# A change to a kernel

A Trainium2 kernel in Tile. Each change is traced through the code before it is run; then its result is given, and at the end why.

## The inputs

From the reference program:

~~~python
D_MODEL = 1024
BATCH = 1
SEQ = 512
DEPTH = 1
ATTN_HEAD_DIM = 64
ATTN_Q_HEADS = 16
ATTN_KV_HEADS = 2
ATTN_GROUP = ATTN_Q_HEADS // ATTN_KV_HEADS
ATTN_WIDTH = ATTN_Q_HEADS * ATTN_HEAD_DIM
ATTN_KV_WIDTH = ATTN_KV_HEADS * ATTN_HEAD_DIM
WINDOW = 128
ATTN_BLOCK = 128
HGRN_EXPAND = 128
HGRN_HEADS = D_MODEL // HGRN_EXPAND
HGRN_K = HGRN_EXPAND
HGRN_V = D_MODEL // HGRN_HEADS
HGRN_KEY_WIDTH = HGRN_HEADS * HGRN_K
HGRN_WIDTH = HGRN_HEADS * HGRN_V
CHUNK = 64
FFN_HIDDEN = -(-(8 * D_MODEL) // (3 * 256)) * 256
EPS = 1e-6
NEG_INF = -1e30
IN_SPLITS = (ATTN_WIDTH, ATTN_KV_WIDTH, ATTN_KV_WIDTH,
             HGRN_KEY_WIDTH, HGRN_KEY_WIDTH, HGRN_WIDTH, HGRN_WIDTH,
             D_MODEL, D_MODEL)
IN_WIDTH = sum(IN_SPLITS)
kernel_name = "hybrid_swa_sink_hgrn2_gated_block"
_drawn_inputs = setup_inputs
def setup_inputs(seed: int = 0) -> dict:
    key = jax.random.key(seed)
    ks = jax.random.split(key, 20)
    D, F = D_MODEL, FFN_HIDDEN
    nrm = lambda k, shape, fan_in: jax.random.normal(k, shape, jnp.float32) * fan_in ** -0.5
    gain = lambda k, shape: 1.0 + 0.05 * jax.random.normal(k, shape, jnp.float32)
    return {
        "x": jax.random.normal(ks[0], (BATCH, SEQ, D), jnp.float32),
        "norm_mix_g": gain(ks[1], (DEPTH, D)),
        "w_in": nrm(ks[2], (DEPTH, D, IN_WIDTH), D),
        "b_in": 0.01 * jax.random.normal(ks[3], (DEPTH, IN_WIDTH), jnp.float32),
        "attn_sinks": 0.5 * jax.random.normal(ks[4], (DEPTH, ATTN_Q_HEADS), jnp.float32),
        "hgrn_lb_logits": gain(ks[5], (DEPTH + 1, HGRN_KEY_WIDTH)),
        "hgrn_norm_g": gain(ks[6], (DEPTH, HGRN_WIDTH)),
        "w_branch_attn": nrm(ks[7], (DEPTH, ATTN_WIDTH, D), ATTN_WIDTH),
        "w_branch_hgrn": nrm(ks[8], (DEPTH, HGRN_WIDTH, D), HGRN_WIDTH),
        "w_out": nrm(ks[9], (DEPTH, D, D), D),
        "norm_ffn_g": gain(ks[10], (DEPTH, D)),
        "w_ffn_gate": nrm(ks[11], (DEPTH, D, F), D),
        "w_ffn_up": nrm(ks[12], (DEPTH, D, F), D),
        "w_ffn_down": nrm(ks[13], (DEPTH, F, D), F),
        "norm_final_g": gain(ks[14], (D,)),
    }
def setup_inputs(seed=0):
    import zlib
    import numpy as np
    out = dict(_drawn_inputs(seed))
    spreads = {}
    factors = {'b_in': 5.456, 'attn_sinks': 8.0, 'hgrn_lb_logits': 8.0, 'hgrn_norm_g': 3.5}
    for name, (base, spread) in spreads.items():
        noise = np.random.default_rng([zlib.crc32(name.encode()), seed]).standard_normal(out[name].shape)
        drawn = base * np.exp(spread * noise) if base else spread * noise
        out[name] = __import__('jax').numpy.asarray(drawn.astype(out[name].dtype))
    for name, factor in factors.items():
        out[name] = (out[name] * factor).astype(out[name].dtype)
    return out
~~~

## The kernel

This version passes the check below.

~~~python
from contextlib import ExitStack
import concourse.bass as bass
import concourse.tile as tile
from concourse import mybir
from concourse._compat import with_exitstack
from concourse.masks import make_identity
F32 = mybir.dt.float32
F32R = mybir.dt.float32r
U32 = mybir.dt.uint32
AF = mybir.ActivationFunctionType
ALU = mybir.AluOpType
AX = mybir.AxisListType
P = 128
S = 512
NT = S // P
D = 1024
KD = D // P
HID = 2816
NF = HID // P
EPS = 1e-6
NEG = -1e30
C_K, C_V, C_HQ, C_HF, C_HI, C_HG, C_GA, C_GB = (
    1024, 1152, 1280, 2304, 3328, 4352, 5376, 6400)
TAIL_F = 4
WARM = 28
AHEAD = 2
class Weights:
    def __init__(self, nc, pool, units):
        self.nc, self.pool = nc, pool
        self.units = units
        self.raw = {}
        self.grans = []
        for u, (kind, *_rest) in enumerate(units):
            self.grans += [(u, kind, 0), (u, kind, 1)]
        self.ready = {}
        self.done = 0
        self.pos = 0
    def load(self, u):
        if u >= len(self.units) or u in self.raw:
            return
        kind, w, c0 = self.units[u]
        t = self.pool.tile([P, 2048], F32, tag="raw", bufs=2, name=f"raw{u}")
        if kind == "f":
            self.nc.sync.dma_start(
                t.rearrange("p (f n) -> p f n", f=2),
                w[c0 * P:(c0 + 2) * P, :].rearrange("(f p) n -> p f n", p=P))
        else:
            self.nc.sync.dma_start(
                t.rearrange("p (k n) -> p k n", k=KD),
                w[:, c0:c0 + 256].rearrange("(k p) n -> p k n", p=P))
        self.raw[u] = t
    def load_half(self, u, half):
        kind, w, c0 = self.units[u]
        if u not in self.raw:
            self.raw[u] = self.pool.tile([P, 2048], F32, tag="raw", bufs=2, name=f"raw{u}")
        self.nc.sync.dma_start(
            self.raw[u].rearrange("p (k n) -> p k n", k=KD)[:, :, half * P:half * P + P],
            w[:, c0 + half * P:c0 + half * P + P].rearrange("(k p) n -> p k n", p=P))
    def split(self, i, pool=None, bufs=3, high=None, low=None):
        u, kind, half = self.grans[i]
        self.load(u)
        if u:
            self.load(u + 1)
        nc, raw = self.nc, self.raw[u]
        if kind == "c":
            src = raw.rearrange("p (k n) -> p k n", k=KD)[:, :, half * P:(half + 1) * P]
            shape = dict(k=KD)
        else:
            n = 256 if kind == "k" else 1024
            src = raw[:, half * 1024:(half + 1) * 1024].rearrange("p (k n) -> p k n", n=n)
            shape = dict(n=n)
        pool = pool or self.pool
        h = pool.tile([P, 1024], F32R, tag="wh", bufs=bufs, name=f"wh{i}")
        l = pool.tile([P, 1024], F32R, tag="wl", bufs=bufs, name=f"wl{i}")
        hv = h.rearrange("p (k n) -> p k n", **shape)
        lv = l.rearrange("p (k n) -> p k n", **shape)
        if high is None:
            nc.scalar.activation(hv, src, AF.Copy)
        else:
            high.tensor_copy(hv, src)
        (low or nc.vector).tensor_tensor(lv, src, hv.bitcast(F32), ALU.subtract)
        self.ready[i] = (hv, lv)
        self.done = i + 1
    def get(self, limit=None):
        i = self.pos
        self.pos += 1
        last = min(i + AHEAD, len(self.grans) - 1 if limit is None else limit)
        while self.done <= last:
            self.split(self.done)
        return self.ready.pop(i)
@with_exitstack
def block_kernel(ctx: ExitStack, tc: tile.TileContext, x, norm_mix_g, w_in, b_in,
                 attn_sinks, hgrn_lb_logits, hgrn_norm_g, w_branch_attn, w_branch_hgrn,
                 w_out, norm_ffn_g, w_ffn_gate, w_ffn_up, w_ffn_down, norm_final_g, out):
    nc = tc.nc
    dve, pool_e, pe = nc.vector, nc.gpsimd, nc.tensor
    tables = dict(last=None)
    def act(out_, in_, func, **kw):
        if func not in (AF.Sigmoid, AF.Exp, AF.Ln):
            return nc.scalar.activation(out_, in_, func, **kw)
        if tables["last"] is None:
            ins = nc.scalar.activation(out_, in_, func, **kw)
        else:
            with tc.issue_after(tables["last"]):
                ins = nc.scalar.activation(out_, in_, func, **kw)
        tables["last"] = getattr(ins, "ins", ins)
        return ins
    tt, stt = dve.tensor_tensor, dve.scalar_tensor_tensor
    x2, out2 = x[0], out[0]
    w_in, w_ba, w_bh, w_out = w_in[0], w_branch_attn[0], w_branch_hgrn[0], w_out[0]
    w_g, w_u, w_d = w_ffn_gate[0], w_ffn_up[0], w_ffn_down[0]
    def newpool(name, side, space=None):
        kw = dict(space=space) if space is not None else {}
        kw["reuse_waits"] = "tile"
        return tc.alloc_tile_pool(name=name, bufs=1, side=side, **kw)
    units = [("c", w_in, C_K), ("c", w_in, 0)]
    for p in range(1, 4):
        units += [("c", w_in, 256 * p), ("c", w_in, C_GA + 256 * (p - 1))]
    units += [("c", w_in, C_GA + 768)]
    for p in range(4):
        units += [("k", w_in, C_HI + 256 * p), ("c", w_in, C_HF + 256 * p),
                  ("c", w_in, C_HQ + 256 * p), ("c", w_in, C_HG + 256 * p)]
    for p in range(4):
        units += [("c", w_ba, 256 * p)]
    for p in range(4):
        units += [("c", w_in, C_GB + 256 * p), ("c", w_bh, 256 * p)]
    units += [("k", w_out, 256 * p) for p in range(4)]
    for p in range(NF // 2):
        units += [("c", w_g, 256 * p), ("c", w_u, 256 * p)]
    units += [("f", w_d, 2 * p) for p in range(NF // 2)]
    cst = newpool("cst", "left")
    wpool = newpool("w", "left")
    upool = newpool("u", "left")
    W = Weights(nc, wpool, units)
    ident = cst.tile([P, P], F32, name="ident")
    make_identity(nc, ident)
    ones = cst.tile([P, P], F32, name="ones")
    dve.memset(ones, 1.0)
    neghalf = cst.tile([P, 16], F32, name="neghalf")
    dve.memset(neghalf, -0.5)
    low = cst.tile([P, P], F32, name="low")
    pool_e.affine_select(low, ones, pattern=[[-1, P]], compare_op=ALU.is_ge, fill=0.0,
                         base=0, channel_multiplier=1)
    up = cst.tile([P, P], F32, name="up")
    pool_e.affine_select(up, ones, pattern=[[1, P]], compare_op=ALU.is_ge, fill=0.0,
                         base=0, channel_multiplier=-1)
    reset = cst.tile([P, S], F32, name="reset")
    dve.memset(reset, 1.0)
    dve.memset(reset.rearrange("p (a b) -> p a b", b=64)[:, :, 0:1], 0.0)
    low_m = low.bitcast(U32).unsqueeze(1).broadcast_to([P, NT, P])
    up_m = up.bitcast(U32).unsqueeze(1).broadcast_to([P, NT, P])
    spool = newpool("start", "right")
    psum = newpool("ps", "left", bass.MemoryType.PSUM)
    def ps1(shape, name):
        return psum.tile(shape, F32, tag="s1", bufs=3, name=name)
    def ps2(shape, name):
        return psum.tile(shape, F32, tag="s2", bufs=1, name=name)
    def psb(shape, name):
        return psum.tile(shape, F32, tag="big", bufs=3, name=name)
    xt = spool.tile([P, NT, D], F32, name="xt")
    rows = spool.tile([90, P], F32, name="rows")
    grow = spool.tile([8, P], F32, name="grow")
    def asrows(v):
        return v.rearrange("a (r c) -> (a r) c", c=P)
    def load_x(t):
        nc.sync.dma_start(xt[:, t, :], x2[t * P:(t + 1) * P, :])
    nc.scalar.dma_start(grow, asrows(norm_mix_g))
    load_x(0)
    load_x(1)
    W.load_half(0, 0)
    load_x(2)
    W.load_half(0, 1)
    load_x(3)
    W.load_half(1, 0)
    W.load_half(1, 1)
    nc.sync.dma_start(rows[0:58, :], asrows(b_in))
    nc.sync.dma_start(rows[58:66, :], asrows(norm_ffn_g))
    nc.sync.dma_start(rows[66:74, :], asrows(hgrn_norm_g))
    nc.sync.dma_start(rows[74:90, :], asrows(hgrn_lb_logits))
    sinks = cst.tile([P, 16], F32, name="sinks")
    nc.sync.dma_start(sinks, attn_sinks.broadcast_to([P, 16]))
    hib = cst.tile([P, D], F32, name="hib")
    nc.sync.dma_start(hib, b_in[0:1, C_HI:C_HI + D].broadcast_to([P, D]))
    pg = psb([P, P], "pg")
    for _ in range(WARM):
        pe.transpose(pg, ident, ident)
    prm = cst.tile([P, 90], F32, name="prm")
    g_mix = cst.tile([P, 8], F32, name="g_mix")
    uh = upool.tile([P, KD, S], F32R, name="uh")
    ul = upool.tile([P, KD, S], F32R, name="ul")
    def rms_scale(dst, ssq, n, tmp):
        dve.tensor_scalar(tmp, ssq, 1.0 / n, EPS, ALU.mult, ALU.add)
        pool_e.tensor_tensor(dst, tmp, neghalf[:, 0:tmp.shape[-1]], ALU.pow)
    def row_broadcast(dst, col, sp):
        diag = sp.tile([P, NT, P], F32, tag="diag", name="diag")
        for t in range(NT):
            dve.tensor_scalar(diag[:, t, :], ident, col[:, t:t + 1], None, ALU.mult)
        ps = ps1([P, S], "ps_bc")
        pe.matmul(ps, ones, diag.rearrange("p t c -> p (t c)"), start=True, stop=True)
        dve.tensor_copy(dst, ps)
    ssq = spool.tile([P, NT], F32, name="ssq")
    rstd = spool.tile([P, NT], F32, name="rstd")
    def normalize(t):
        junk = spool.tile([P, D], F32, tag="junk", bufs=2, name="junk")
        act(junk, xt[:, t, :], AF.Square, accum_out=ssq[:, t:t + 1])
        rms_scale(rstd[:, t:t + 1], ssq[:, t:t + 1], D, ssq[:, t:t + 1])
        dve.tensor_scalar(xt[:, t, :], xt[:, t, :], rstd[:, t:t + 1], None, ALU.mult)
    def transposed(half):
        xa = ps2([P, 4, 256], "xa")
        xb = [ps1([P, 2, 256], "xb") for _ in range(2)]
        views = [xa[:, j, :] for j in range(4)]
        views += [xb[j // 2][:, j % 2, :] for j in range(4)]
        for t2 in range(2):
            t = 2 * half + t2
            if half == 0:
                normalize(t)
            for j in range(KD):
                pe.transpose(views[j][:, t2 * P:t2 * P + P], xt[:, t, j * P:(j + 1) * P],
                             ident)
        return views
    def split_u(half, views):
        hs = slice(half * 256, half * 256 + 256)
        for j in range(KD):
            act(uh[:, j, hs], views[j], AF.Copy, scale=g_mix[:, j:j + 1])
            stt(ul[:, j, hs], views[j], g_mix[:, j:j + 1], uh.bitcast(F32)[:, j, hs],
                ALU.mult, ALU.subtract)
    def project_half(ps, w, half):
        (wh, wl), hs = w, slice(half * 256, half * 256 + 256)
        for k in range(KD):
            pe.matmul(ps[:, hs], wh[:, k, :], uh[:, k, hs], start=k == 0, stop=False)
            pe.matmul(ps[:, hs], wh[:, k, :], ul[:, k, hs], start=False, stop=False)
        for k in range(KD):
            pe.matmul(ps[:, hs], wl[:, k, :], uh[:, k, hs], start=False, stop=k == KD - 1)
    pe.transpose(pg[:, 0:8], grow, ident[0:8, 0:8])
    act(g_mix, pg[:, 0:8], AF.Copy)
    views = transposed(0)
    W.split(0)
    split_u(0, views)
    W.split(1, high=dve, low=pool_e)
    for t in (2, 3):
        normalize(t)
    views = transposed(1)
    psk, psv0 = psb([P, S], "ps_k"), psb([P, S], "ps_v")
    w0, w1 = W.get(limit=1), W.get(limit=1)
    project_half(psk, w0, 0)
    project_half(psv0, w1, 0)
    split_u(1, views)
    W.split(2, low=pool_e)
    w2 = W.get(limit=2)
    psq0 = psb([P, S], "ps_q0")
    project_half(psq0, w2, 0)
    project_half(psk, w0, 1)
    project_half(psv0, w1, 1)
    project_half(psq0, w2, 1)
    pp = ps1([P, 90], "pp")
    pe.transpose(pp, rows, ident[0:90, 0:90])
    dve.tensor_copy(prm, pp)
    g_ffn, g_hn, lg0, lg1 = prm[:, 58:66], prm[:, 66:74], prm[:, 74:82], prm[:, 82:90]
    sink8 = cst.tile([P, 16], F32, name="sink8")
    dve.tensor_scalar(sink8, sinks, 8.0, None, ALU.mult)
    spool.release()
    gpool = newpool("gates", "left")
    ypool = newpool("y", "right")
    h1 = newpool("h1", "right")
    ap = newpool("attn", "right")
    m1 = gpool.tile([P, KD, S], F32, name="m1")
    yh = ypool.tile([P, KD, S], F32R, tag="h", name="yh")
    yl = ypool.tile([P, KD, S], F32R, tag="l", name="yl")
    lb = cst.tile([P, 8], F32, name="lb")
    omlb = cst.tile([P, 8], F32, name="omlb")
    nhfb = cst.tile([P, 8], F32, name="nhfb")
    def lower_bounds():
        lmx = h1.tile([P, 8], F32, name="lmx")
        le = h1.tile([P, 16], F32, name="le")
        lsum = h1.tile([P, 8], F32, name="lsum")
        tt(lmx, lg0, lg1, ALU.max)
        tt(le[:, 0:8], lg0, lmx, ALU.subtract)
        tt(le[:, 8:16], lg1, lmx, ALU.subtract)
        act(le, le, AF.Exp)
        tt(lsum, le[:, 0:8], le[:, 8:16], ALU.add)
        dve.reciprocal(lsum, lsum)
        tt(lb, le[:, 0:8], lsum, ALU.mult)
        dve.tensor_scalar(omlb, lb, -1.0, 1.0, ALU.mult, ALU.add)
        dve.tensor_scalar(nhfb, prm[:, C_HF // P:C_HF // P + 8], -1.0, None, ALU.mult)
    def bias(col):
        return prm[:, col // P:col // P + 1]
    def mm3(ps, wh, wl, ah, al):
        for k in range(KD):
            pe.matmul(ps, wh[:, k, :], ah[:, k, :], start=k == 0, stop=False)
            pe.matmul(ps, wh[:, k, :], al[:, k, :], start=False, stop=False)
            pe.matmul(ps, wl[:, k, :], ah[:, k, :], start=False, stop=k == KD - 1)
            if k in (2, 5):
                yield
    def mm3n(ps, ah, al, t, wh, wl, k0, first, last):
        ts = slice(t * P, (t + 1) * P)
        for k in range(4):
            pe.matmul(ps, ah[:, k0 + k, ts], wh[:, k, :], start=first and k == 0, stop=False)
            pe.matmul(ps, ah[:, k0 + k, ts], wl[:, k, :], start=False, stop=False)
            pe.matmul(ps, al[:, k0 + k, ts], wh[:, k, :], start=False,
                      stop=last and k == 3)
    def project(evac, ah=uh, al=ul):
        wh, wl = W.get()
        ps = psb([P, S], "ps_big")
        yield from mm3(ps, wh, wl, ah, al)
        evac(ps)
        yield
    khh = [ap.tile([P, S], F32R, name=f"khh{g}") for g in range(2)]
    kll = [ap.tile([P, S], F32R, name=f"kll{g}") for g in range(2)]
    vhl = [ap.tile([P, NT, P], F32R, name=f"vhl{g}") for g in range(2)]
    bk = bias(C_K)
    for g in range(2):
        gs = slice(g * 64, g * 64 + 64)
        for half in range(2):
            hs = slice(half * 64, half * 64 + 64)
            act(khh[g][hs], psk[gs], AF.Identity, bias=bk[gs])
        for half in range(2):
            stt(kll[g][half * 64:half * 64 + 64], psk[gs], bk[gs], khh[g].bitcast(F32)[gs],
                ALU.add, ALU.subtract)
    vT = ap.tile([P, 2, S], F32, tag="yq", bufs=1, name="vT")[:, 0, :]
    act(vT, psv0, AF.Identity, bias=bias(C_V))
    def values():
        psv = ps1([P, NT, P], "psv")
        for n in range(NT):
            pe.transpose(psv[:, n, :], vT[:, n * P:(n + 1) * P], ident)
        for g in range(2):
            gs = slice(g * 64, g * 64 + 64)
            act(vhl[g][:, :, 0:64], psv[:, :, gs], AF.Copy)
            tt(vhl[g][:, :, 64:128], psv[:, :, gs], vhl[g].bitcast(F32)[:, :, 0:64],
               ALU.subtract)
    qsts = {}
    def evac_q(c):
        def go(ps):
            bq = bias(c)
            for par in range(2):
                q = ap.tile([P, S], F32R, tag="q", bufs=8, name="qst")
                rs = slice(par * 64, par * 64 + 64)
                ot = slice(64 - par * 64, 128 - par * 64)
                act(q[rs], ps[rs], AF.Identity, bias=bq[rs])
                stt(q[ot], ps[rs], bq[rs], q.bitcast(F32)[rs], ALU.add, ALU.subtract)
                qsts[c // 64 + par] = q
        return go
    def evac_ga(j):
        def go(ps):
            act(m1[:, j, :], ps, AF.Identity, bias=bias(C_GA + P * j))
        return go
    yqs, sts, terms_of = {}, {}, {}
    def scores(i, n):
        g = i // 2
        ns = slice(n * P, (n + 1) * P)
        sc = ps2([P, 4, 256], "sc")
        for a in range(4):
            q = qsts[4 * i + a][:, ns]
            if n == 0:
                o, ks = sc[:, a, 128:256], ns
            else:
                o, ks = sc[:, a, :], slice((n - 1) * P, (n + 1) * P)
            pe.matmul(o, q, khh[g][:, ks], start=True, stop=False)
            pe.matmul(o, q, kll[g][:, ks], start=False, stop=True)
        st = ap.tile([P, 4, 129], F32, tag="S", bufs=2, name="st")
        pool_e.tensor_copy(st[:, :, 128:129], sink8[:, 4 * i:4 * i + 4].unsqueeze(2))
        if n == 0:
            pool_e.memset(st[:, :, 0:128], NEG)
        else:
            act(st[:, :, 0:128], sc[:, :, 0:128], AF.Copy)
        dve.copy_predicated(st[:, :, 0:128], low_m, sc[:, :, 128:256])
        mx = ap.tile([P, 4], F32, tag="mx", bufs=2, name="mx")
        dve.tensor_reduce(mx, st, AX.X, ALU.max)
        dve.tensor_scalar(mx, mx, -0.125, None, ALU.mult)
        sm = ap.tile([P, 4], F32, tag="sm", bufs=2, name="sm")
        for a in range(4):
            act(st[:, a, :], st[:, a, :], AF.Exp, scale=0.125, bias=mx[:, a:a + 1],
                accum_out=sm[:, a:a + 1])
        dve.reciprocal(sm, sm)
        pr = st[:, :, 0:128]
        tt(pr, pr, sm.unsqueeze(2).broadcast_to([P, 4, P]), ALU.mult)
        sts[i, n] = pr
    def probs(i, n):
        pr = sts.pop((i, n))
        pt = ps1([P, 4, P], "pt")
        for a in range(4):
            pe.transpose(pt[:, a, :], pr[:, a, :], ident)
        ph = ap.tile([P, 4, P], F32R, tag="ph", bufs=2, name="ph")
        pl = ap.tile([P, 4, P], F32R, tag="pl", bufs=2, name="pl")
        act(ph, pt, AF.Copy)
        tt(pl, pt, ph.bitcast(F32), ALU.subtract)
        if n == 0:
            terms = [(n, ph), (n, pl)]
        else:
            cur, prev = [], []
            for nm, src in (("h", ph), ("l", pl)):
                c = ap.tile([P, 4, P], F32R, tag="c" + nm, bufs=1, name="c" + nm)
                pool_e.affine_select(c, src.bitcast(F32), pattern=[[0, 4], [1, P]],
                                     compare_op=ALU.is_ge, fill=0.0, base=0,
                                     channel_multiplier=-1)
                v = ap.tile([P, 4, P], F32R, tag="v" + nm, bufs=1, name="v" + nm)
                pool_e.affine_select(v, src.bitcast(F32), pattern=[[0, 4], [-1, P]],
                                     compare_op=ALU.is_ge, fill=0.0, base=-1,
                                     channel_multiplier=1)
                cur.append((n, c))
                prev.append((n - 1, v))
            terms = cur + prev
        terms_of[i, n] = terms
    def outputs(i, n):
        g = i // 2
        ns = slice(n * P, (n + 1) * P)
        if n == 0:
            yqs[i] = ap.tile([P, 2, S], F32, tag="yq", bufs=1, name="yq")
        yq = yqs[i]
        terms = terms_of.pop((i, n))
        pv = ps1([P, 4, P], "pv")
        for j, (kb, r) in enumerate(terms):
            pe.matmul(pv, vhl[g][:, kb, :], r, start=j == 0, stop=j == len(terms) - 1)
        lo = ap.tile([64, 4, P], F32, tag="lo", bufs=1, name="lo")
        act(lo, pv[64:128], AF.Copy)
        for par in range(2):
            sel = lambda z: z.rearrange("p (m two) c -> p m two c", two=2)[:, :, par, :]
            tt(yq[par * 64:par * 64 + 64, :, ns], sel(pv[0:64]), sel(lo), ALU.add)
        if n == NT - 1:
            ks = slice(2 * i, 2 * i + 2)
            act(yh[:, ks, :], yq, AF.Copy)
            tt(yl[:, ks, :], yq, yh.bitcast(F32)[:, ks, :], ALU.subtract)
    pools = {}
    def open_hgrn():
        ap.release()
        pools["o"] = newpool("o", "left")
        pools["h"] = newpool("h2", "right")
        pools["of"] = pools["o"].tile([P, KD, S], F32, name="of")
        pools["aT"] = [pools["h"].tile([P, NT, P], F32, name=f"aT{i}") for i in range(2)]
        for a in pools["aT"]:
            pool_e.memset(a, 0.0)
    def v8(z):
        return z.rearrange("p (n c) -> p n c", c=64)
    def v42(z):
        return z.rearrange("p (s two c) -> p s two c", two=2, c=64)
    hd_state = [dict() for _ in range(8)]
    vals = {}
    def T(tag, shape=(P, S), bufs=1, pool=None):
        return (pool or pools["h"]).tile(list(shape), F32, tag=tag, bufs=bufs, name=tag)
    def evac_f(hd):
        def go(ps):
            z = hd_state[hd]
            z["sn"], z["lf"] = T("sn", bufs=2, pool=h1), T("lf", bufs=4, pool=h1)
            act(z["lf"], ps, AF.Sigmoid, bias=bias(C_HF + P * hd))
            act(z["sn"], ps, AF.Sigmoid, bias=nhfb[:, hd:hd + 1], scale=-1.0)
            dve.tensor_scalar(z["lf"], z["lf"], omlb[:, hd:hd + 1], lb[:, hd:hd + 1],
                              ALU.mult, ALU.add)
        return go
    def evac_hq(hd):
        def go(ps):
            q = hd_state[hd]["q"] = T("q", bufs=2, pool=h1)
            bq = bias(C_HQ + P * hd)
            act(q, ps, AF.Sigmoid, bias=bq)
            stt(q, ps, bq, q, ALU.add, ALU.mult)
        return go
    def evac_hg(hd):
        def go(ps):
            sg = hd_state[hd]["sg"] = T("sg", bufs=4)
            act(sg, ps, AF.Sigmoid, bias=bias(C_HG + P * hd))
            act(m1[:, hd, :], m1[:, hd, :], AF.Sigmoid)
        return go
    def values_hgrn(p):
        wa, wb = W.get(), W.get()
        v = vals[p] = T("v", (P, NT, 256), 2, h1)
        for tp in range(2):
            ps = psb([P, 2, 256], "ps_v")
            for t2 in range(2):
                t = 2 * tp + t2
                mm3n(ps[:, t2, :], uh, ul, t, *wa, 0, True, False)
                yield
                mm3n(ps[:, t2, :], uh, ul, t, *wb, 4, False, True)
                tt(v[:, t, :], ps[:, t2, :], hib[:, 256 * p:256 * p + 256], ALU.add)
                if t2:
                    yield
    def hgrn_log(hd):
        z = hd_state[hd]
        act(z["lf"], z["lf"], AF.Ln)
    def hgrn_prep(hd):
        z = hd_state[hd]
        sn, g, q = z["sn"], z["lf"], z["q"]
        om = omlb[:, hd:hd + 1]
        b = g
        dve.tensor_tensor_scan(b, reset, g, 0.0, ALU.mult, ALU.add)
        b8 = v8(b)
        d = T("d")
        tt(v8(d), b8, b8[:, :, 31:32].broadcast_to([P, 8, 64]), ALU.subtract)
        e = T("e", bufs=2)
        tt(v8(e), b8[:, :, 63:64].broadcast_to([P, 8, 64]), b8, ALU.subtract)
        E1, E2 = T("E1", bufs=2), T("E2", bufs=2)
        act(E1, d, AF.Exp)
        act(E2, d, AF.Exp, scale=-1.0)
        act(e, e, AF.Exp)
        EB = b
        act(EB, b, AF.Exp)
        dec = T("dec", (P, 8), 2)
        dve.tensor_copy(dec, v8(EB)[:, :, 63])
        dec2 = T("dec2", (P, NT), 2)
        d42 = dec.rearrange("p (s two) -> p s two", two=2)
        tt(dec2, d42[:, :, 0], d42[:, :, 1], ALU.mult)
        tt(E1, q, E1, ALU.mult)
        stt(E2, sn, om, E2, ALU.mult, ALU.mult)
        K0 = T("K0", (P, NT, 64), 2)
        QE1 = T("QE1", (P, NT, 64), 2)
        KS, QS = e, EB
        stt(K0, v42(sn)[:, :, 0, :], om, v42(e)[:, :, 0, :], ALU.mult, ALU.mult)
        stt(v42(KS)[:, :, 1, :], v42(sn)[:, :, 1, :], om, v42(e)[:, :, 1, :],
            ALU.mult, ALU.mult)
        tt(v42(KS)[:, :, 0, :], K0, d42[:, :, 1:2].broadcast_to([P, NT, 64]), ALU.mult)
        tt(QE1, v42(q)[:, :, 1, :], v42(EB)[:, :, 1, :], ALU.mult)
        tt(v42(QS)[:, :, 0, :], v42(q)[:, :, 0, :], v42(EB)[:, :, 0, :], ALU.mult)
        tt(v42(QS)[:, :, 1, :], QE1, d42[:, :, 0:1].broadcast_to([P, NT, 64]), ALU.mult)
        z.update(E1=E1, E2=E2, K0=K0, QE1=QE1, KS=KS, QS=QS, dec2=dec2)
    def hgrn_intra(hd):
        z = hd_state[hd]
        pa = ps1([P, NT, P], "pa")
        pc = ps1([P, 2, P], "pc")
        for s in range(NT):
            ss = slice(s * P, (s + 1) * P)
            pe.matmul(pa[:, s, :], z["E2"][:, ss], z["E1"][:, ss], start=True, stop=True)
        for s in range(2):
            flat = [z[n].rearrange("p s c -> p (s c)")[:, s * P:(s + 1) * P]
                    for n in ("K0", "QE1")]
            pe.matmul(pc[:, s, :], *flat, start=True, stop=True)
        A = pools["aT"][hd % 2]
        dve.copy_predicated(A, up_m, pa)
        for par in range(2):
            ps = slice(par * 64, par * 64 + 64)
            dve.tensor_copy(
                A.rearrange("p (s two) c -> p s two c", two=2)[0:64, :, par, 64:128],
                pc[ps, :, ps])
    def hgrn_keys(hd):
        z = hd_state[hd]
        pk = ps1([P, 3, P], "pk")
        for s in range(3):
            pe.transpose(pk[:, s, :], z["KS"][:, s * P:(s + 1) * P], ident)
        kT = z["kT"] = T("kT", (P, 3, P))
        act(kT, pk, AF.Copy)
    def hgrn_states(hd):
        z = hd_state[hd]
        vs = z["v"] = vals[hd // 2][:, :, (hd % 2) * P:(hd % 2) * P + P]
        pu = ps1([P, 3, P], "pu")
        for s in range(3):
            pe.matmul(pu[:, s, :], z["kT"][:, s, :], vs[:, s, :], start=True, stop=True)
        st = z["st"] = T("st", (P, 3, P))
        dve.tensor_copy(st[:, 0, :], pu[:, 0, :])
        for s in (1, 2):
            stt(st[:, s, :], st[:, s - 1, :], z["dec2"][:, s:s + 1], pu[:, s, :],
                ALU.mult, ALU.add)
    def hgrn_outputs(hd):
        z = hd_state[hd]
        A = pools["aT"][hd % 2]
        po = ps1([P, NT, P], "po")
        for s in range(NT):
            pe.matmul(po[:, s, :], A[:, s, :], z["v"][:, s, :], start=True, stop=s == 0)
            if s:
                pe.matmul(po[:, s, :], z["QS"][:, s * P:(s + 1) * P], z["st"][:, s - 1, :],
                          start=False, stop=True)
        sq = z["sq"] = T("sq", (P, NT, P))
        act(sq, po, AF.Square)
        ss4, r4 = T("ss4", (P, NT), 2), T("r4", (P, NT), 2)
        dve.tensor_reduce(ss4, sq, AX.X, ALU.add)
        rms_scale(r4, ss4, P, ss4)
        tt(sq, po, r4.unsqueeze(2).broadcast_to([P, NT, P]), ALU.mult)
    def hgrn_gate(hd):
        z = hd_state[hd]
        pt = ps1([P, NT, P], "pot")
        for s in range(NT):
            pe.transpose(pt[:, s, :], z["sq"][:, s, :], ident)
        stt(pools["of"][:, hd, :], pt.rearrange("p s c -> p (s c)"), g_hn[:, hd:hd + 1],
            z["sg"], ALU.mult, ALU.mult)
    def evac_ya(j):
        def go(ps):
            tt(m1[:, j, :], ps, m1[:, j, :], ALU.mult)
        return go
    def stream():
        evac_q(0)(psq0)
        for i in range(4):
            for a in range(2):
                if i or a:
                    yield from project(evac_q(256 * i + P * a))
            if i:
                for a in range(2):
                    yield from project(evac_ga(2 * i - 2 + a))
        for a in range(2):
            yield from project(evac_ga(6 + a))
        for p in range(4):
            yield from values_hgrn(p)
            for ev in (evac_f, evac_hq, evac_hg):
                for a in range(2):
                    yield from project(ev(2 * p + a))
        for j in range(KD):
            yield from project(evac_ya(j), yh, yl)
    beside = {}
    def at(slot, f, *args):
        beside.setdefault(slot, []).append((f, args))
    at(0, values)
    at(3, lower_bounds)
    for s in range(16):
        g0 = 3 * (1 + s)
        at(g0, scores, s // 4, s % 4)
        at(g0 + 4, probs, s // 4, s % 4)
        at(g0 + 8, outputs, s // 4, s % 4)
    at(3 * (1 + 15) + 8, open_hgrn)
    for p in range(4):
        g0 = 3 * (15 + 8 * p) + 24
        for a in range(2):
            hd = 2 * p + a
            at(g0, hgrn_log, hd)
            at(g0 + 2 * a + 1, hgrn_prep, hd)
            o = g0 + 8 + 9 * a
            for dt, f in ((0, hgrn_intra), (1, hgrn_keys), (3, hgrn_states),
                          (6, hgrn_outputs), (10, hgrn_gate)):
                at(o + dt, f, hd)
    slot = 0
    for _ in stream():
        for f, args in beside.pop(slot, ()):
            f(*args)
        slot += 1
    for s in sorted(beside):
        for f, args in beside[s]:
            f(*args)
    pools["h"].release()
    h1.release()
    ohlp = newpool("ohl", "right")
    mp = newpool("m", "right")
    oh = ohlp.tile([P, KD, S], F32R, name="oh")
    ol = ohlp.tile([P, KD, S], F32R, name="ol")
    for j in range(KD):
        act(oh[:, j, :], pools["of"][:, j, :], AF.Copy)
        tt(ol[:, j, :], pools["of"][:, j, :], oh.bitcast(F32)[:, j, :], ALU.subtract)
    def run(gen):
        for _ in gen:
            pass
    mh = ypool.tile([P, KD, S], F32R, tag="h", name="mh")
    ml = ypool.tile([P, KD, S], F32R, tag="l", name="ml")
    for p in range(4):
        sgs = []
        def evac_gb(j):
            def go(ps):
                sg = mp.tile([P, S], F32, tag="sg", bufs=3, name="sgm")
                act(sg, ps, AF.Sigmoid, bias=bias(C_GB + P * j))
                sgs.append(sg)
            return go
        def evac_yb(j, sg):
            def go(ps):
                t = mp.tile([P, S], F32, tag="mt", bufs=2, name="mt")
                tt(t, ps, sg, ALU.mult)
                tt(t, t, m1[:, j, :], ALU.add)
                act(mh[:, j, :], t, AF.Copy)
                tt(ml[:, j, :], t, mh.bitcast(F32)[:, j, :], ALU.subtract)
            return go
        for a in range(2):
            run(project(evac_gb(2 * p + a)))
        for a in range(2):
            run(project(evac_yb(2 * p + a, sgs[a]), oh, ol))
    mp.release()
    ohlp.release()
    pools["o"].release()
    gpool.release()
    upool.release()
    hpool = newpool("hn", "left")
    u2pool = newpool("u2", "left")
    rp = newpool("r", "right")
    hn = hpool.tile([P, NT, D], F32, name="hn")
    for t in range(NT):
        nc.sync.dma_start(hn[:, t, :], x2[t * P:(t + 1) * P, :])
    u2h = u2pool.tile([P, KD, S], F32R, name="u2h")
    R = u2pool.tile([P, S], F32, name="R")
    u2l = u2pool.tile([P, KD, S], F32R, name="u2l")
    sq2 = rp.tile([P, NT, 4], F32, name="sq2")
    for c in range(4):
        cs = slice(256 * c, 256 * c + 256)
        pss = [(psb if t < 2 else ps1)([P, 256], "ps_o") for t in range(NT)]
        for half in range(2):
            wh, wl = W.get()
            for t in range(NT):
                mm3n(pss[t], mh, ml, t, wh, wl, 4 * half, half == 0, half == 1)
        px = ps2([P, 2, S], "px")
        for t in range(NT):
            tt(hn[:, t, cs], pss[t], hn[:, t, cs], ALU.add)
            for jj in range(2):
                j = 2 * c + jj
                pe.transpose(px[:, jj, t * P:(t + 1) * P], hn[:, t, j * P:(j + 1) * P], ident)
            jk = rp.tile([P, 256], F32, tag="jk", bufs=2, name="jk")
            act(jk, hn[:, t, cs], AF.Square, accum_out=sq2[:, t, c:c + 1])
        for jj in range(2):
            j = 2 * c + jj
            act(u2h[:, j, :], px[:, jj, :], AF.Copy, scale=g_ffn[:, j:j + 1])
            stt(u2l[:, j, :], px[:, jj, :], g_ffn[:, j:j + 1], u2h.bitcast(F32)[:, j, :],
                ALU.mult, ALU.subtract)
    sq = rp.tile([P, NT], F32, name="sq2s")
    dve.tensor_reduce(sq, sq2, AX.X, ALU.add)
    rstd2 = u2pool.tile([P, NT], F32, name="rstd2")
    rms_scale(rstd2, sq, D, sq)
    rp.release()
    ypool.release()
    zpool = newpool("z", "right")
    fp = newpool("f", "right")
    zh = zpool.tile([P, NF, S], F32R, name="zh")
    zl = zpool.tile([P, NF, S], F32R, name="zl")
    def fproject(then=None):
        wh, wl = W.get(limit=len(W.grans) - 1 - TAIL_F)
        ps = psb([P, S], "ps_f")
        run(mm3(ps, wh, wl, u2h, u2l))
        if then:
            then()
        return ps
    for p in range(NF // 2):
        gs = []
        for a in range(2):
            zg = fp.tile([P, S], F32, tag="zg", bufs=2, name="zg")
            first = p == 0 and a == 0
            tt(zg, fproject((lambda: row_broadcast(R, rstd2, u2pool)) if first else None),
               R, ALU.mult)
            sg = fp.tile([P, S], F32, tag="sg", bufs=2, name="sgf")
            act(sg, zg, AF.Sigmoid)
            pool_e.tensor_tensor(zg, zg, sg, ALU.mult)
            pool_e.tensor_tensor(zg, zg, R, ALU.mult)
            gs.append(zg)
        for a in range(2):
            f = 2 * p + a
            z = fp.tile([P, S], F32, tag="z", bufs=2, name="zz")
            tt(z, fproject(), gs[a], ALU.mult)
            act(zh[:, f, :], z, AF.Copy)
            tt(zl[:, f, :], z, zh.bitcast(F32)[:, f, :], ALU.subtract)
    fp.release()
    u2pool.release()
    wd = newpool("wd", "left")
    dp = newpool("d", "right")
    gfin = dp.tile([P, D], F32, name="gfin")
    nc.sync.dma_start(gfin, norm_final_g.unsqueeze(0).broadcast_to([P, D]))
    acc0 = ps2([P, 2, S], "acc0")
    acc = [[acc0[:, 0, :], acc0[:, 1, :]],
           [ps1([P, S], "acc1"), ps1([P, S], "acc1")],
           [ps1([P, S], "acc2"), psb([P, S], "acc2")],
           [psb([P, S], "acc3"), psb([P, S], "acc3")]]
    def down(t, f, wh, wl, halves):
        ts = slice(t * P, (t + 1) * P)
        for ah, wv in ((zh, wh), (zh, wl), (zl, wh)):
            for half in halves:
                pe.matmul(acc[t][half], ah[:, f, ts], wv[:, 0, half * S:half * S + S],
                          start=f == 0 and ah is zh and wv is wh,
                          stop=f == NF - 1 and ah is zl)
    for f in range(NF - TAIL_F):
        wh, wl = W.get(limit=len(W.grans) - 1 - TAIL_F)
        for t in range(NT):
            down(t, f, wh, wl, (0, 1))
    first = len(W.grans) - TAIL_F
    for i in range(first, len(W.grans)):
        W.split(i, wd, TAIL_F)
    for t in range(NT):
        y = dp.tile([P, D], F32, tag="y", bufs=2, name="yo")
        jk = dp.tile([P, D], F32, tag="jk", bufs=1, name="jkd")
        s2 = dp.tile([P, 4], F32, tag="s2", bufs=2, name="s2d")
        def residual(half):
            for c in (2 * half, 2 * half + 1):
                cs = slice(c * 256, c * 256 + 256)
                o = (c % 2) * 256
                tt(y[:, cs], acc[t][half][:, o:o + 256], hn[:, t, cs], ALU.add)
                act(jk[:, cs], y[:, cs], AF.Square, accum_out=s2[:, c:c + 1])
        for half in range(2):
            for f in range(NF - TAIL_F, NF):
                down(t, f, *W.ready[first + f - (NF - TAIL_F)], (half,))
            if t:
                residual(half)
        if not t:
            residual(0)
            residual(1)
        ya = dp.tile([P, S], F32, tag="ya", bufs=2, name="ya")
        pool_e.tensor_tensor(ya, y[:, 0:S], gfin[:, 0:S], ALU.mult)
        s1 = dp.tile([P, 1], F32, tag="s1", bufs=2, name="s1d")
        dve.tensor_reduce(s1, s2, AX.X, ALU.add)
        r1 = dp.tile([P, 1], F32, tag="r1", bufs=2, name="r1d")
        rms_scale(r1, s1, D, s1)
        dve.tensor_scalar(ya, ya, r1, None, ALU.mult)
        nc.sync.dma_start(out2[t * P:(t + 1) * P, 0:S], ya)
        stt(y[:, S:D], y[:, S:D], r1, gfin[:, S:D], ALU.mult, ALU.mult)
        nc.sync.dma_start(out2[t * P:(t + 1) * P, S:D], y[:, S:D])
    for pl in (dp, zpool):
        pl.release()
    for pl in (wd, hpool, wpool, cst):
        pl.release()
    psum.release()
_INS = ["x", "norm_mix_g", "w_in", "b_in", "attn_sinks", "hgrn_lb_logits", "hgrn_norm_g",
        "w_branch_attn", "w_branch_hgrn", "w_out", "norm_ffn_g", "w_ffn_gate", "w_ffn_up",
        "w_ffn_down", "norm_final_g"]
_OUTS = [((1, 512, 1024), "float32")]
def kernel(**inputs):
    import numpy as _np
    import concourse.bacc as _bacc
    import concourse.tile as _tile
    from concourse import mybir as _mybir
    from concourse.bass_utils import run_bass_kernel_spmd as _run
    nc = _bacc.Bacc("TRN2", target_bir_lowering=False, num_devices=1)
    arrays, args = {}, []
    for name in _INS:
        a = _np.ascontiguousarray(inputs[name])
        arrays[f"in_{name}_dram"] = a
        args.append(nc.dram_tensor(f"in_{name}_dram", a.shape, _mybir.dt.from_np(a.dtype),
                                   kind="ExternalInput").ap())
    for i, (shape, dtype) in enumerate(_OUTS):
        dt = _mybir.dt.from_np(_np.dtype(dtype))
        args.append(nc.dram_tensor(f"out_{i}_dram", shape, dt, kind="ExternalOutput").ap())
    with _tile.TileContext(nc, schedule_with_timeline_sim=True) as tc:
        block_kernel(tc, *args)
    r = _run(nc, [arrays], core_ids=[0])
    return r.results[0]["out_0_dram"]
~~~

## The check

Each version is built for the chip and then run in the instruction-level simulator with its race detector on. The run must end, and the outputs must be finite and agree with the reference within bounds. A version can fail by a data race, a semaphore race, a deadlock, NaN or inf, wrong values, a read of memory that it has not written, or a refusal by the build. The simulator fills memory that was never written with NaN and refuses most reads of bytes that still belong to an earlier tile. Tile gives a tile its slot at its first write; tiles of one tag take their slots in the order in which the code first writes them, while other ready work may be reordered; a deadlock over slots is found when the kernel is built. The race detector takes semaphore waits and drains, with what follows from them, as order. Queue order serves between TensorE's matmuls and transposes, except in the row-tile case below; on another engine it does not order a compute instruction's write after an earlier compute instruction's read, whatever the distance. It also counts as data races, when nothing orders them, two engines on one PSUM bank and 32-partition quadrant, reads included; two matmuls from different row tiles of one tiling mode into one bank and quadrant; and two Pool instructions in which different Q7 cores both read or both write the same 16 partitions, the cores being counted from each operand's start partition. A wait on an engine's compute instruction covers its earlier compute instructions. Most reads of SBUF or PSUM bytes last written under another tensor's name are refused, padding included.

## Change 1, to the kernel above

~~~diff
--- before.py
+++ after.py
@@ -95,6 +95,8 @@
     nc = tc.nc
     dve, pool_e, pe = nc.vector, nc.gpsimd, nc.tensor
     tables = dict(last=None)
+    def raw_ins(ins):
+        return getattr(ins, "ins", ins)
     def act(out_, in_, func, **kw):
         if func not in (AF.Sigmoid, AF.Exp, AF.Ln):
             return nc.scalar.activation(out_, in_, func, **kw)
@@ -103,7 +105,7 @@
         else:
             with tc.issue_after(tables["last"]):
                 ins = nc.scalar.activation(out_, in_, func, **kw)
-        tables["last"] = getattr(ins, "ins", ins)
+        tables["last"] = raw_ins(ins)
         return ins
     tt, stt = dve.tensor_tensor, dve.scalar_tensor_tensor
     x2, out2 = x[0], out[0]
@@ -122,8 +124,11 @@
                   ("c", w_in, C_HQ + 256 * p), ("c", w_in, C_HG + 256 * p)]
     for p in range(4):
         units += [("c", w_ba, 256 * p)]
+    units += [("c", w_in, C_GB), ("c", w_in, C_GB + 256)]
     for p in range(4):
-        units += [("c", w_in, C_GB + 256 * p), ("c", w_bh, 256 * p)]
+        units += [("c", w_bh, 256 * p)]
+        if p < 2:
+            units += [("c", w_in, C_GB + 512 + 256 * p)]
     units += [("k", w_out, 256 * p) for p in range(4)]
     for p in range(NF // 2):
         units += [("c", w_g, 256 * p), ("c", w_u, 256 * p)]
@@ -221,9 +226,10 @@
     def split_u(half, views):
         hs = slice(half * 256, half * 256 + 256)
         for j in range(KD):
-            act(uh[:, j, hs], views[j], AF.Copy, scale=g_mix[:, j:j + 1])
-            stt(ul[:, j, hs], views[j], g_mix[:, j:j + 1], uh.bitcast(F32)[:, j, hs],
+            ins = act(uh[:, j, hs], views[j], AF.Copy, scale=g_mix[:, j:j + 1])
+            ins2 = stt(ul[:, j, hs], views[j], g_mix[:, j:j + 1], uh.bitcast(F32)[:, j, hs],
                 ALU.mult, ALU.subtract)
+        return raw_ins(ins), raw_ins(ins2)
     def project_half(ps, w, half):
         (wh, wl), hs = w, slice(half * 256, half * 256 + 256)
         for k in range(KD):
@@ -235,10 +241,12 @@
     act(g_mix, pg[:, 0:8], AF.Copy)
     views = transposed(0)
     W.split(0)
-    split_u(0, views)
-    W.split(1, high=dve, low=pool_e)
-    for t in (2, 3):
-        normalize(t)
+    after_h, after_l = split_u(0, views)
+    with tc.issue_after(after_l):
+        W.split(1, high=dve, low=pool_e)
+    with tc.issue_after(after_h):
+        for t in (2, 3):
+            normalize(t)
     views = transposed(1)
     psk, psv0 = psb([P, S], "ps_k"), psb([P, S], "ps_v")
     w0, w1 = W.get(limit=1), W.get(limit=1)
@@ -632,26 +640,27 @@
             pass
     mh = ypool.tile([P, KD, S], F32R, tag="h", name="mh")
     ml = ypool.tile([P, KD, S], F32R, tag="l", name="ml")
-    for p in range(4):
-        sgs = []
-        def evac_gb(j):
-            def go(ps):
-                sg = mp.tile([P, S], F32, tag="sg", bufs=3, name="sgm")
-                act(sg, ps, AF.Sigmoid, bias=bias(C_GB + P * j))
-                sgs.append(sg)
-            return go
-        def evac_yb(j, sg):
-            def go(ps):
-                t = mp.tile([P, S], F32, tag="mt", bufs=2, name="mt")
-                tt(t, ps, sg, ALU.mult)
-                tt(t, t, m1[:, j, :], ALU.add)
-                act(mh[:, j, :], t, AF.Copy)
-                tt(ml[:, j, :], t, mh.bitcast(F32)[:, j, :], ALU.subtract)
-            return go
-        for a in range(2):
-            run(project(evac_gb(2 * p + a)))
-        for a in range(2):
-            run(project(evac_yb(2 * p + a, sgs[a]), oh, ol))
+    sgs = {}
+    def evac_gb(j):
+        def go(ps):
+            sgs[j] = mp.tile([P, S], F32, tag="sg", bufs=6, name="sgm")
+            act(sgs[j], ps, AF.Sigmoid, bias=bias(C_GB + P * j))
+        return go
+    def evac_yb(j):
+        def go(ps):
+            t = mp.tile([P, S], F32, tag="mt", bufs=2, name="mt")
+            tt(t, ps, sgs[j], ALU.mult)
+            tt(t, t, m1[:, j, :], ALU.add)
+            act(mh[:, j, :], t, AF.Copy)
+            tt(ml[:, j, :], t, mh.bitcast(F32)[:, j, :], ALU.subtract)
+        return go
+    for j in range(4):
+        run(project(evac_gb(j)))
+    for j in range(KD):
+        run(project(evac_yb(j), oh, ol))
+        if j % 2 and j < 4:
+            for a in range(2):
+                run(project(evac_gb(j + 3 + a)))
     mp.release()
     ohlp.release()
     pools["o"].release()
~~~

### Trace

1. Diff hunks in order.
 - `raw_ins` is added, and `act` now calls it for `tables["last"]`. No buffer is touched.
 - `units`: the GB and `w_bh` entries are reordered. This affects the weight streaming order through tags `raw`, `wh`, `wl`.
 - `split_u` keeps the return values of its last `act` and `stt` and returns them raw.
 - `W.split(1, ...)` goes under `issue_after(after_l)`, and `normalize(2)` and `normalize(3)` under `issue_after(after_h)`.
 - The gated merge loop is flattened: tag `sg` goes from 3 to 6 slots, `sgs` becomes a dict, and the project calls come in a new order.

2. `raw_ins` has the body `getattr(ins, "ins", ins)`, the same expression that `act` used inline. It is defined before `act` is called, and `split_u`, nested in the same function, sees it. This closes at once.

3. Does the new unit order match the new consumption order? After the four `w_ba` units the list is GB+0, GB+256, then p=0: bh 0, GB+512; p=1: bh 256, GB+768; p=2: bh 512; p=3: bh 768. Each "c" unit gives two granules of 128 columns.
 Consumer: `for j in range(4)` takes four granules, GB columns 0, 128, 256, 384, which are gb 0..3. Then j=0 and j=1 take the granules of bh 0. At j=1, `j % 2 and j < 4` holds and `evac_gb(j + 3 + a)` gives gb 4 and 5, which are columns 512 and 640 from GB+512. j=2 and j=3 take bh 256. At j=3, gb 6 and 7 take GB+768, columns 768 and 896. j=4 and j=5 take bh 512, j=6 and j=7 take bh 768. At j=5 and 7 the condition is false.
 The counts are 8 gb and 8 bh on each side, so the following `("k", w_out, ...)` units start at the same granule as before. Every weight meets its own evacuation.

4. Bias columns: `bias(C_GB + P * j)` for j=7 is 7296 // 128 = 57, the last of the 58 `b_in` rows in `prm`. For j=0 it is 50. Both are written by the transposed `rows`, so all eight are in bounds.

5. Could `sgs[j]` be read before it is written, or after its slot was reused? `sgs[j] = mp.tile(...)` followed by `act(sgs[j], ps, AF.Sigmoid, ...)` runs at `evac(ps)` inside `run`, so the dict has the entry before any later `evac_yb`. yb(0..3) read 0..3; yb(4), yb(5) read the entries made after yb(1); yb(6), yb(7) read those made after yb(3).
 Slots: gb 0..3 take four, gb 4 and 5 take the fifth and sixth. gb 6 needs the slot of gb 0, whose only reader `tt(t, ps, sgs[0], ALU.mult)` belongs to yb(0), traced earlier; gb 7 likewise waits for yb(1). First writes follow code order 0..7. The live peak: after gb 4 and 5, entries 2..5 are unread, and adding 6 and 7 after yb(3) leaves 4..7 live, four of six. No slot wait points forward.

6. Does the Sigmoid chain make a cycle with those slots? `act` puts each Sigmoid behind the previous table function on ACT with a backward edge. gb 6's Sigmoid waits for gb 5's Sigmoid and for yb(0)'s DVE multiply; that multiply needs only the ps of yb(0), gb 0's Sigmoid and an `mt` slot. The `mt` tag keeps 2 slots, released by yb's own ACT copy and DVE subtract. Every edge points to earlier code, so there is no cycle.

7. Weight and PSUM slots in that loop: `W.get()` splits up to two granules ahead with 3 slots in `wh` and `wl`. `load(u + 1)` holds at most two `raw` tiles, as its pattern by position is unchanged. The projection takes one `big` bank per call, 512 fp32 = 2 KiB, out of 3, released by its evacuation. The yb evacuation reads PSUM in its first `tt` only, with `sgs[j]` and `t` in SBUF: one PSUM input, which is legal for VectorE.

8. Space: growth is 3 × 2 KiB = 6 KiB in `mp`. Live per partition in that phase: `cst` about 9 KiB, `w` 16+12+12 = 40, `u` 32, `gates` 16, `o` 16, `y` 32, `ohl` 32, `mp` 12+4 = 16. The sum is about 193 KiB, against the roughly 208 KiB usable that the Trainium skill's SBUF page states. The margin exceeds 5 KiB, and h2 and h1 are released beforehand.

9. `split_u` returns: the loop runs j=0..7, so `ins` is the ACT copy of j=7 and `ins2` the DVE op of j=7. The operands are unchanged. The names are bound because `KD` is 8, and `split_u(1, views)` ignores the result.

10. `with tc.issue_after(after_l): W.split(1, high=dve, low=pool_e)`. Granule 1 is `(0, "c", 1)`: `self.load(0)` returns early as u=0 is in `raw`, and `if u:` skips the other load, so no DMA is traced here. The DVE `tensor_copy(hv, src)` gets an edge behind the j=7 `stt`; the Pool subtraction is on another engine, gets none, and still waits for `hv` through data. Does the j=7 `stt` depend on granule 1? It needs `views`, `g_mix` and `uh`, none of which comes from `wh1`, `wl1` or `raw0`. The edge is backward and acyclic. `wh` slots: granules 0, 1, 2 take three slots, none of them reused yet.

11. `with tc.issue_after(after_h)` around `normalize(2)` and `normalize(3)`: the Square on ACT goes behind the j=7 copy. Square is not in `(Sigmoid, Exp, Ln)`, so no nested context arises. Does split_u(0) wait on normalize(2)? Its `views` come from `xt[:, 0]` and `xt[:, 1]`, normalized inside `transposed(0)`. The `junk` tag has two slots, both taken by t=0 and 1; t=2 waits for the Square of t=0, which precedes the transposes. No cycle appears.

12. Could the NoSync edge replace a needed wait between the same two instructions? The Square of t=2 reads `xt[:, 2]` and writes `junk` and `ssq[:, 2:3]`; the j=7 copy reads PSUM and writes `uh`. There is no shared byte. The DVE copy writes `wh1` and reads `raw0`; the `stt` writes `ul`. No data dependency lies under either edge, so nothing is lost, and all other waits stay derived from accesses.

13. `transposed(1)` reuses `s2` and two `s1` slots after split_u(0) has read them; it needs normalize(2) and (3), which follow split_u(0)'s ACT work. That is the same direction as the slot waits, so the build finds an order.

14. Forecast: arithmetic is unchanged and only issue order and buffering move. The riskiest new access is gb 6 and 7 writing the reused `sg` slots 0 and 1, closed by their readers in yb(0) and yb(1) being traced before `run(project(evac_gb(j + 3 + a)))` at j=3. No fault is found, and a pass is expected.

Verdict before the run: it passes the check (chance of passing: 95 in 100).

### Result

The version passed the check.

## Why change 1 passed

A near version was refused by the build:

~~~text
AssertionError: matmul output free dimension mismatch: expected 128 (rhs free dimension), but got 256
  line 814, in kernel: block_kernel(tc, *args)
  line 686, in block_kernel: mm3n(pss[t], mh, ml, t, wh, wl, 4 * half, half == 0, half == 1)
  line 306, in mm3n: pe.matmul(ps, ah[:, k0 + k, ts], wh[:, k, :], start=first and k == 0, stop=False)
~~~

From that version to this one:

~~~diff
--- before.py
+++ after.py
@@ -125,6 +125,5 @@
     for p in range(4):
         units += [("c", w_ba, 256 * p)]
-    for p in range(4):
-        units += [("c", w_in, C_GB), ("c", w_in, C_GB + 256)]
+    units += [("c", w_in, C_GB), ("c", w_in, C_GB + 256)]
     for p in range(4):
         units += [("c", w_bh, 256 * p)]
~~~

The easiest place to break was the order of `units`. `W.get()` hands out granules purely by position, so the list must hold exactly what the merge loop consumes, in its order. It does: `units += [("c", w_in, C_GB), ("c", w_in, C_GB + 256)]` stands once, outside any loop, and the next loop adds four `w_bh` units and two more GB units. That is 8 units, 16 granules, for 8 calls of `evac_gb` and 8 of `evac_yb`.

The near version put the GB pair inside `for p in range(4):`, giving 8 units there in place of 2, so 14 units and 28 granules for the same 16 calls. Surplus "c" granules have the same shape as `w_bh` ones, so the merge loop raised nothing. The first `W.get()` for `w_out` then received a "c" granule, whose rows are 128 wide where a "k" granule's are 256. `pss[t]` is `[P, 256]`, hence "expected 128 (rhs free dimension), but got 256" at `mm3n`. The deciding rule comes from the code; the message confirms it.

The `issue_after` edges point backward to instructions already traced, and `sg` slots 0 and 1 are read by `evac_yb(0)` and `evac_yb(1)` before being needed again.

The trace in hindsight. Step 3 decided it: it paired the granules with their consumers and found 8 and 8, so `w_out` starts at the right granule. Step 13 has one false count: "reuses `s2` and two `s1` slots". `s1` has `bufs=3`, `transposed(0)` takes two of them, and `transposed(1)` takes two more, so one `s1` slot must be reused. The direction of the wait, and so the conclusion, stays. The result settles the slot and ordering doubts of steps 5, 6, 10 and 11 for the build and the simulator; a run on the chip is not run.

To carry over. When a change reorders a weight list that is consumed by position, count the granules added by each loop against the consumer's calls, and check that the next group of a different shape still starts at the same position.
